# A change to a kernel

A Trainium2 kernel in raw Bass. Each change is traced through the code before it is run; then its result is given, and at the end why.

## The inputs

From the reference program:

~~~python
D_MODEL = 1024
BATCH = 1
SEQ = 2048
DEPTH = 1
N_MIXERS = 4
BLOCK = 128
EPS = 1e-6
SB_HEADS = 16
SB_HEAD_DIM = D_MODEL // SB_HEADS
SB_WIDTH = SB_HEADS * SB_HEAD_DIM
GM_WIDTH = 2 * D_MODEL
GM_CHUNK = 128
GM_GROUPS = 16
CV_WIDTH = 2 * D_MODEL
CV_KERNEL = 31
FX_HEADS = 16
FX_HEAD_DIM = D_MODEL // FX_HEADS
FX_WIDTH = FX_HEADS * FX_HEAD_DIM
kernel_name = "hybrid_sb_gmlp_conv_fox_trunk"
_drawn_inputs = setup_inputs
def setup_inputs(seed: int = 0) -> dict:
    key = jax.random.key(seed)
    ks = iter(jax.random.split(key, 32))
    nA, nB, nC, nD = _layer_counts()
    f32 = jnp.float32
    def nrm(shape, scale):
        return jax.random.normal(next(ks), shape, f32) * scale
    def gain(n, width):
        return 1.0 + nrm((n, width), 0.02)
    d_in = D_MODEL ** -0.5
    return {
        "x": nrm((BATCH, SEQ, D_MODEL), 1.0),
        "a_norm": gain(nA, D_MODEL),
        "a_w_in": nrm((nA, D_MODEL, 4 * SB_WIDTH), d_in),
        "a_w_out": nrm((nA, SB_WIDTH, D_MODEL), SB_WIDTH ** -0.5),
        "b_norm": gain(nB, D_MODEL),
        "b_w_in": nrm((nB, D_MODEL, 3 * GM_WIDTH), d_in),
        "b_v_ln_g": gain(nB, GM_WIDTH),
        "b_v_ln_b": nrm((nB, GM_WIDTH), 0.02),
        "b_w_s": nrm((nB, GM_GROUPS, GM_CHUNK, GM_CHUNK), GM_CHUNK ** -0.5),
        "b_b_s": 1.0 + nrm((nB, GM_GROUPS, GM_CHUNK), 0.1),
        "b_w_out": nrm((nB, GM_WIDTH, D_MODEL), GM_WIDTH ** -0.5),
        "c_norm": gain(nC, D_MODEL),
        "c_w_in": nrm((nC, D_MODEL, 3 * CV_WIDTH), d_in),
        "c_conv_w": nrm((nC, CV_KERNEL, CV_WIDTH), CV_KERNEL ** -0.5),
        "c_conv_b": nrm((nC, CV_WIDTH), 0.02),
        "c_ln_g": gain(nC, CV_WIDTH),
        "c_ln_b": nrm((nC, CV_WIDTH), 0.02),
        "c_w_out": nrm((nC, CV_WIDTH, D_MODEL), CV_WIDTH ** -0.5),
        "d_norm": gain(nD, D_MODEL),
        "d_w_in": nrm((nD, D_MODEL, 4 * FX_WIDTH + FX_HEADS), d_in),
        "d_b_f": 3.0 + nrm((nD, FX_HEADS), 0.5),
        "d_w_out": nrm((nD, FX_WIDTH, D_MODEL), FX_WIDTH ** -0.5),
        "final_norm": 1.0 + nrm((D_MODEL,), 0.02),
    }
def setup_inputs(seed=0):
    import zlib
    import numpy as np
    out = dict(_drawn_inputs(seed))
    spreads = {}
    factors = {'a_norm': 4.658, 'final_norm': 2.825}
    for name, (base, spread) in spreads.items():
        noise = np.random.default_rng([zlib.crc32(name.encode()), seed]).standard_normal(out[name].shape)
        drawn = base * np.exp(spread * noise) if base else spread * noise
        out[name] = __import__('jax').numpy.asarray(drawn.astype(out[name].dtype))
    for name, factor in factors.items():
        out[name] = (out[name] * factor).astype(out[name].dtype)
    return out
~~~

## The kernel

This version passes the check below. Parts that the changes do not touch are left out, as marked.

~~~python
import concourse.bass as bass
from concourse import mybir
from contextlib import ExitStack
F32 = mybir.dt.float32
F32R = mybir.dt.float32r
BF16 = mybir.dt.bfloat16
ALU = mybir.AluOpType
ACT = mybir.ActivationFunctionType
P = 128
S = 2048
D = 1024
H = 16
DH = D // H
KT = D // P
NB = S // P
CH = 512
NC = S // CH
CB = CH // P
EPS = 1e-6
Z_SCALE = DH ** -0.5
F32_BYTES = 4
TILE = KT * P * F32_BYTES
HEAD = S * F32_BYTES
TOP = 229344
AT_W_HI = TOP - TILE
AT_W_LO = TOP - 2 * TILE
AT_KL = AT_W_LO - 3 * HEAD // NC
AT_KH = AT_KL - HEAD
AT_Q = AT_KH - HEAD
AT_DV = AT_Q - HEAD
AT_SPARE = AT_DV - HEAD
AT_GATE1 = AT_SPARE - HEAD
def place(nc, name, shape, dt, offset):
    return nc.alloc_sbuf_tensor_at(name, shape, dt, offset=offset)
def as_f32(ap):
    return ap.bitcast(F32)
def pass_waits(eng, passed):
    eng.sem_inc(passed, 1)
def rms_chain(nc, dve, chain, count, mean_sq, root, recip, tmp):
    def link(ins):
        nonlocal count
        ins.then_inc(chain, 1)
        count = count + 1
        dve.wait_ge(chain, count)
    link(nc.vector.reciprocal(recip, root))
    link(nc.vector.tensor_tensor(tmp, recip, recip, ALU.mult))
    link(nc.vector.tensor_tensor(tmp, tmp, mean_sq, ALU.mult))
    link(nc.vector.tensor_scalar(tmp, tmp, -0.5, 1.5, ALU.mult, ALU.add))
    link(nc.vector.tensor_tensor(recip, recip, tmp, ALU.mult))
    return count
CHAIN = 5
def phase_norm_and_v(nc, x, xT, a_norm, w_v, w_qkg, v_dram, hT_hi, hT_lo, ident, raw, xT_row, s_tile, s_vout, s_zout,
                     tile0_hi, tile0_lo):
    with ExitStack() as ctx:
        def sb(name, shape, dt):
            return ctx.enter_context(nc.sbuf_tensor(name, shape, dt))
        def pb(name):
            return ctx.enter_context(nc.psum_tensor(name, [P, CH], F32))
        def sem(name):
            return ctx.enter_context(nc.semaphore(name))
# ... lines 61 to 97 left out
        QW = KT // 2
# ... lines 99 to 104 left out
                def load_w(n):
                    half, q = n // QW, n % QW
                    sp.dma_start(w_raw[n], w_v[half, :, 2 * q:2 * q + 2, :]).then_inc(s_wraw[n], 16)
                def load_x(s, p, first=False):
                    if not first:
                        sp.wait_ge(s_sumsq, s - 1)
                    sp.dma_start(xt[:, p, :], x[bass.ds(s * P, P), :]).then_inc(s_x[p], 16)
                def load_xT(s, p, first=False):
                    if not first:
                        sp.wait_ge(s_lo, s - 1)
                    sp.dma_start(xT_row[:, p, :], xT[s].rearrange("p k t -> p (k t)")).then_inc(s_xT[p], 16)
# ... lines 116 to 145 left out
            def _(pool):
                nc.gpsimd.memset(ident[:], 0.0).then_inc(s_ident, 1)
                pool.wait_ge(s_ident, 1)
                nc.gpsimd.affine_select(out=ident[:], in_=ident[:], compare_op=ALU.not_equal, fill=1.0, base=0,
                                        pattern=[[-1, P]], channel_multiplier=1).then_inc(s_ident, 1)
                with pool.Fori(0, NB // 2) as i:
                    for p in range(2):
                        pool.wait_ge(s_lo, 2 * i + p + 1)
                        pass_waits(pool, s_passed)
                        nc.gpsimd.tensor_copy(hT_lo[:, :, bass.ts(2 * i + p, P)], as_f32(stg_lo[p][:])).then_inc(s_keep_lo, 1)
            @block.scalar
            def _(act):
                def squares(s, p, first=False):
                    act.wait_ge(s_x[p], 8 * (s - p) + 16)
                    if not first:
                        act.wait_ge(s_sumsq, s)
                    nc.scalar.activation(junk[:], xt[:, p, :], ACT.Square,
                                         accum_out=stat[:, p, 0:1]).then_inc(s_sumsq, 1)
                    act.wait_ge(s_mean, s + 1)
                    nc.scalar.activation(stat[:, p, 2:3], stat[:, p, 1:2], ACT.Sqrt).then_inc(s_root, 1)
                def stage_hi(s, p, first=False):
                    act.wait_ge(s_xn, s + 1)
                    if not first:
                        act.wait_ge(s_v, s - 1)
                        act.wait_ge(s_keep_hi, s - 1)
                    nc.scalar.activation(stg_hi[p][:].rearrange("p k t -> p (k t)"), xT_row[:, p, :],
                                         ACT.Copy).then_inc(s_hi, 1)
                def evacuate(s, p, block_of_s, half, first=False):
                    act.wait_ge(s_v, s + 1)
                    if half == 0:
                        act.wait_ge(s_chain, CHAIN * (s + 1))
                    if not first:
                        act.wait_ge(s_vout[p], 8 * (s - p))
                    nc.scalar.activation(vst[:, p, :], vp[p][:], ACT.Copy,
                                         scale=scale[:, bass.ds(block_of_s, 1)]).then_inc(s_vst, 1)
                    act.wait_ge(s_vst, s + 1)
                    act.dma_start(v_dram[bass.ds(block_of_s * P, P), half * CH:(half + 1) * CH],
                                  vst[:, p, :]).then_inc(s_vout[p], 16)
                def hi_w(n):
                    if QW <= n < 2 * QW - 1:
                        act.wait_ge(s_wused, n - QW + 1)
                    if n == 2 * QW - 1:
                        act.wait_ge(s_v, NB)
                    act.wait_ge(s_wraw[n], 16)
                    nc.scalar.activation(w_hi[:, quarter[n % QW], :], w_raw[n], ACT.Copy).then_inc(s_whi, 1)
# ... lines 191 to 222 left out
                def statistics(s, p):
                    dve.wait_ge(s_sumsq, s + 1)
                    nc.vector.tensor_scalar(stat[:, p, 1:2], stat[:, p, 0:1], 1.0 / D, EPS, ALU.mult, ALU.add).then_inc(s_mean, 1)
                    dve.wait_ge(s_root, s + 1)
                    rms_chain(nc, dve, s_chain, CHAIN * s, stat[:, p, 1:2], stat[:, p, 2:3], scale[:, bass.ds(s, 1)], stat[:, p, 3:4])
                def normed(s, p):
                    dve.wait_ge(s_xT[p], 8 * (s - p) + 16)
                    block = xT_row[:, p, :].rearrange("p (k t) -> p k t", k=KT)
                    nc.vector.tensor_tensor(block, block, norm_col[:].unsqueeze(2).to_broadcast([P, KT, P]),
                                            ALU.mult).then_inc(s_xn, 1)
                def stage_lo(s, p, first=False):
                    if not first:
                        dve.wait_ge(s_keep_lo, s - 1)
                    dve.wait_ge(s_hi, s + 1)
                    nc.vector.tensor_tensor(stg_lo[p][:].rearrange("p k t -> p (k t)"), xT_row[:, p, :],
                                            as_f32(stg_hi[p][:]).rearrange("p k t -> p (k t)"), ALU.subtract).then_inc(s_lo, 1)
                def keep_hi(s, p):
                    nc.vector.tensor_copy(hT_hi[:, :, bass.ds(s * P, P)], as_f32(stg_hi[p][:])).then_inc(s_keep_hi, 1)
                def lo_w(n):
                    dve.wait_ge(s_whi, n + 1)
                    nc.vector.tensor_tensor(w_lo[:, quarter[n % QW], :], w_raw[n],
                                            as_f32(w_hi[:, quarter[n % QW], :]), ALU.subtract).then_inc(s_wlo, 1)
# ... lines 245 to 277 left out
                def reload(s, p, cols):
                    dve.wait_ge(s_v, s - 1)
                    nc.vector.tensor_copy(stg_hi[p][:], as_f32(hT_hi[:, :, cols]))
                    nc.vector.tensor_copy(stg_lo[p][:], as_f32(hT_lo[:, :, cols])).then_inc(s_stage, 1)
# ... lines 282 to 301 left out
                def products(p, ks):
                    for k in ks:
                        for n, (a, b) in enumerate(((stg_hi, w_hi), (stg_hi, w_lo), (stg_lo, w_hi))):
                            last = nc.tensor.matmul(vp[p][:], a[p][:, k, :], b[:, k, :],
                                                    start=(k == 0 and n == 0), stop=(k == KT - 1 and n == 2))
                    return last
                def project(s, p, staged, count, leaves=False, arrives=False):
                    pe.wait_ge(staged, count)
                    pe.wait_ge(s_vst, s - 1)
                    for q in range(QW):
                        if arrives:
                            pe.wait_ge(s_wlo, QW + q + 1)
                        last = products(p, range(2 * q, 2 * q + 2))
                        if leaves and q < QW - 1:
                            last.then_inc(s_wused, 1)
                    last.then_inc(s_v, 1)
# ... lines 318 to 342 left out
def phase_qkg(nc, w_qkg, v_dram, qk_hi, qk_lo, g_dram, dv_dram, hT_hi, hT_lo, raw, scale_row, s_wraw, s_vout,
              s_zout, tile0_hi, tile0_lo, head0, s_chunk, dv_head0, s_dv0, s_out):
    with ExitStack() as ctx:
        def sb(name, shape, dt):
            return ctx.enter_context(nc.sbuf_tensor(name, shape, dt))
        def sem(name):
            return ctx.enter_context(nc.semaphore(name))
# ... lines 350 to 356 left out
        dv = place(nc, "dv_parts", [P, H, 2, DH], F32R, AT_KH)
        pp = [[ctx.enter_context(nc.psum_tensor(f"proj_ps{p}{c}", [P, CH], F32)) for c in range(NC)] for p in range(2)]
        s_whi1 = sem("tile1_hi_ready")
        s_wlo1 = sem("tile1_lo_ready")
        s_whi = sem("w_hi_ready")
        s_wlo = sem("w_lo_ready")
        s_pp = sem("projection_ready")
        s_scaled = sem("projection_scaled")
        s_ohi = sem("out_hi_ready")
        s_olo = sem("out_lo_ready")
        s_passed = sem("waits_passed_qkg")
        s_va = sem("v_loaded")
        s_dif = sem("dv_ready")
        s_dhi = sem("dv_hi_ready")
        s_dlo = sem("dv_lo_ready")
        s_dout = sem("dv_stored")
        NT = 3 * KT
        NQK = 2 * KT
        with nc.Block() as block:
            @block.sync
            def _(sp):
                sp.dma_start(w_raw[:, 0, :, :], w_qkg[2]).then_inc(s_wraw[0], 16)
                sp.wait_ge(s_zout, 16)
                for p in range(2):
                    sp.wait_ge(s_vout[p], 16 * NB)
                sp.dma_start(va[:], v_dram[0:P, :]).then_inc(s_va, 16)
                sp.dma_start(vb[:], v_dram[1:P + 1, :]).then_inc(s_va, 16)
                def load_dv(t):
                    sp.dma_start(va[:], v_dram[bass.ds(t * P, P), :]).then_inc(s_va, 16)
                    sp.dma_start(vb[:], v_dram[bass.ds(t * P + 1, P), :]).then_inc(s_va, 16)
                def store_dv(t):
                    sp.wait_ge(s_dlo, t + 1)
                    pass_waits(sp, s_passed)
                    sp.dma_start(dv_dram[:, :, t, :].rearrange("h p n -> p h n"),
                                 as_f32(dv[:]).rearrange("p h a n -> p h (a n)")).then_inc(s_dout, 16)
                def load(t, p, first=False):
                    if first:
                        sp.wait_ge(s_wlo1, 1)
                    else:
                        sp.wait_ge(s_wlo, t - 1)
                    sp.dma_start(w_raw[:, p, :, :], w_qkg[t + 2]).then_inc(s_wraw[p], 16)
                def half_ready(t, h):
                    sp.wait_ge(s_olo, NC * t + NC // 2 * (h + 1))
                    return slice(h * S // 2, (h + 1) * S // 2)
                def store(t):
                    rows = bass.ds(t * P, P)
                    for h in range(2):
                        cols = half_ready(t, h)
                        sp.dma_start(qk_hi[rows, cols], out_hi[h][:].rearrange("p c n -> p (c n)")).then_inc(s_out[h], 16)
                        sp.dma_start(qk_lo[rows, cols], out_lo[h][:].rearrange("p c n -> p (c n)")).then_inc(s_out[h], 16)
                def store_gate(t):
                    for h in range(2):
                        cols = half_ready(t, h)
                        sp.dma_start(g_dram[bass.ds((t - NQK) * P, P), cols],
                                     out_lo[h][:].rearrange("p c n -> p (c n)")).then_inc(s_out[h], 16)
                for p in range(2):
                    if p == 1:
                        load(p, p, True)
                    store_dv(p)
                    load_dv(p + 1)
                    store(p)
                with sp.Fori(1, NQK // 2 - 1) as i:
                    for p in range(2):
                        load(2 * i + p, p)
                        store_dv(2 * i + p)
                        load_dv(2 * i + p + 1)
                        store(2 * i + p)
                for p in range(2):
                    load(NQK - 2 + p, p)
                    store_dv(NQK - 2 + p)
                    if p == 0:
                        load_dv(NQK - 1)
                    store(NQK - 2 + p)
                for p in range(2):
                    load(NQK + p, p)
                for h in range(2):
                    sp.wait_ge(s_out[h], 32 * NQK)
                sp.wait_ge(s_dout, 16 * NB)
                for j in range(NC):
                    load_chunk(sp, head0, qk_hi, qk_lo, j, s_chunk[j], with_lo=j < NC - 1)
                sp.dma_start(as_f32(dv_head0[:]), dv_dram[0]).then_inc(s_dv0, 16)
                for p in range(2):
                    store_gate(NQK + p)
                with sp.Fori(NQK // 2 + 1, NT // 2 - 1) as i:
                    for p in range(2):
                        load(2 * i + p, p)
                        store_gate(2 * i + p)
                for p in range(2):
                    store_gate(NT - 2 + p)
            @block.gpsimd
            def _(pool):
                def split(t, p):
                    pool.wait_ge(s_wraw[p], 8 * (t - p) + 16)
                    pool.wait_ge(s_pp, NC * (t - 1))
                    pass_waits(pool, s_passed)
                    nc.gpsimd.tensor_copy(w_hi[p][:], w_raw[:, p, :, :]).then_inc(s_whi, 1)
                    pool.wait_ge(s_whi, t - 1)
                    nc.gpsimd.tensor_tensor(w_lo[p][:], w_raw[:, p, :, :], as_f32(w_hi[p][:]), ALU.subtract).then_inc(s_wlo, 1)
                with pool.Fori(1, NT // 2) as i:
                    for p in range(2):
                        split(2 * i + p, p)
            @block.tensor
            def _(pe):
                def tile(t, p, first):
                    if not first:
                        pe.wait_ge(s_wlo, t - 1)
                    elif p == 1:
                        pe.wait_ge(s_wlo1, 1)
                    for c in range(NC):
                        if not first:
                            pe.wait_ge(s_scaled, NC * (t - 2) + c + 1)
                        cols = slice(c * CH, (c + 1) * CH)
                        for k in range(KT):
                            for n, (a, b) in enumerate(((w_hi, hT_hi), (w_hi, hT_lo), (w_lo, hT_hi))):
                                last = nc.tensor.matmul(pp[p][c][:], a[p][:, k, :], b[:, k, cols],
                                                        start=(k == 0 and n == 0), stop=(k == KT - 1 and n == 2))
                        last.then_inc(s_pp, 1)
                for p in range(2):
                    tile(p, p, True)
                with pe.Fori(1, NT // 2) as i:
                    for p in range(2):
                        tile(2 * i + p, p, False)
            @block.scalar
            def _(act):
                def tile_hi(t, func):
                    for c in range(NC):
                        h, n = c // (NC // 2), c % (NC // 2)
                        act.wait_ge(s_scaled, NC * t + c + 1)
                        out = out_hi[h][:, n, :]
                        nc.scalar.activation(out.bitcast(F32R) if func == ACT.Copy else out, out_lo[h][:, n, :],
                                             func).then_inc(s_ohi, 1)
                def dv_hi_of(t, first=False):
                    act.wait_ge(s_dif, t + 1)
                    if not first:
                        act.wait_ge(s_dout, 16 * t)
                    nc.scalar.activation(dv[:, :, 0, :], va[:].rearrange("p (h n) -> p h n", h=H),
                                         ACT.Copy).then_inc(s_dhi, 1)
                act.wait_ge(s_wraw[1], 16)
                nc.scalar.activation(w_hi[1][:], w_raw[:, 1, :, :], ACT.Copy).then_inc(s_whi1, 1)
                for p in range(2):
                    dv_hi_of(p, first=(p == 0))
                    tile_hi(p, ACT.Copy)
                with act.Fori(1, NQK // 2) as i:
                    for p in range(2):
                        dv_hi_of(2 * i + p)
                        tile_hi(2 * i + p, ACT.Copy)
                with act.Fori(NQK // 2, NT // 2) as i:
                    for p in range(2):
                        tile_hi(2 * i + p, ACT.Sigmoid)
            @block.vector
            def _(dve):
                def dv_lo(t):
                    dve.wait_ge(s_dhi, t + 1)
                    nc.vector.tensor_tensor(dv[:, :, 1, :], va[:].rearrange("p (h n) -> p h n", h=H),
                                            as_f32(dv[:, :, 0, :]), ALU.subtract).then_inc(s_dlo, 1)
                def dif(t):
                    dve.wait_ge(s_va, 32 * (t + 1))
                    nc.vector.tensor_tensor(va[:], vb[:], va[:], ALU.subtract).then_inc(s_dif, 1)
                def tile_lo(t, p, op, stores):
                    def second(c):
                        h, n = c // (NC // 2), c % (NC // 2)
                        dve.wait_ge(s_ohi, NC * t + c + 1)
                        nc.vector.tensor_tensor(out_lo[h][:, n, :], out_lo[h][:, n, :], out_hi[h][:, n, :], op).then_inc(s_olo, 1)
                    for c in range(NC):
                        h, n = c // (NC // 2), c % (NC // 2)
                        if stores is not None and n == 0:
                            dve.wait_ge(s_out[h], stores)
                        dve.wait_ge(s_pp, NC * t + c + 1)
                        nc.vector.tensor_tensor(out_lo[h][:, n, :], pp[p][c][:], scale_row[:, c * CH:(c + 1) * CH],
                                                ALU.mult).then_inc(s_scaled, 1)
                        second(c)
                dve.wait_ge(s_whi1, 1)
                nc.vector.tensor_tensor(w_lo[1][:], w_raw[:, 1, :, :], as_f32(w_hi[1][:]), ALU.subtract).then_inc(s_wlo1, 1)
                for p in range(2):
                    dif(p)
                    dv_lo(p)
                    tile_lo(p, p, ALU.subtract, 32 * p if p else None)
                with dve.Fori(1, NQK // 2) as i:
                    for p in range(2):
                        dif(2 * i + p)
                        dv_lo(2 * i + p)
                        tile_lo(2 * i + p, p, ALU.subtract, 64 * i + 32 * p)
                with dve.Fori(NQK // 2, NT // 2) as i:
                    for p in range(2):
                        tile_lo(2 * i + p, p, ALU.mult, 16 * (2 * i + p) + 16 * NQK)
def load_chunk(sp, head, qk_hi, qk_lo, j, loaded, with_hi=True, with_lo=True):
    q_t, kh_t, kl_t = head
    cols = slice(j * CH, (j + 1) * CH)
    for half in range(2):
        rows = slice(half * DH, (half + 1) * DH)
        if with_hi:
            sp.dma_start(as_f32(q_t[rows, cols]), (qk_hi, qk_lo)[half][0:DH, cols]).then_inc(loaded, 16)
            sp.dma_start(as_f32(kh_t[rows, cols]), qk_hi[D:D + DH, cols]).then_inc(loaded, 16)
        if with_lo:
            sp.dma_start(as_f32(kl_t[rows, cols]), qk_lo[D:D + DH, cols]).then_inc(loaded, 16)
def head_steps():
    return [(c, j, r) for c in range(NC) for j in range(c, NC) for r in range(CB)]
STEPS = head_steps()
HS = len(STEPS)
PAIR = 2 * HS
LEAD_SCORES = 9
LEAD_SCAN = 6
LEAD_TURN = 3
RU, RZ, RT, RO = 4, 2, 4, 2
def phase_attention(nc, qk_hi, qk_lo, v_dram, dv_dram, g_dram, w_out, o_hi, o_lo, wo_hi, wo_lo, ident, vT, head0,
                    s_chunk, dv_head0, s_dv, s_gout, s_oout, first_hi, first_lo, gate1, s_gate1):
    with ExitStack() as ctx:
        def sb(name, shape, dt):
            return ctx.enter_context(nc.sbuf_tensor(name, shape, dt))
        def pb(name):
            return ctx.enter_context(nc.psum_tensor(name, [P, CH], F32))
        def sem(name):
            return ctx.enter_context(nc.semaphore(name))
        q_t = [head0[0], sb("q_parts1", [P, S], F32R)]
        kh_t = [head0[1], sb("k_hi_twice1", [P, S], F32R)]
        kl_t = [head0[2], sb("k_lo_twice1", [P, S], F32R)]
        dv_t = [dv_head0, sb("dv_head1", [P, NB, P], F32R)]
        v_first = place(nc, "v_first_rows", [NB, D], F32, AT_SPARE)
        og_hi = place(nc, "first_o_hi", [P, KT, GT], F32, AT_KL)
        og_lo = place(nc, "first_o_lo", [P, KT, GT], F32, AT_DV)
        gate = place(nc, "first_gate", [P, KT, GT], F32, AT_SPARE)
        u_t = [[sb(f"u{n}_{r}", [P, CH], F32) for r in range(CB)] for n in range(RU)]
        rt_hi = [sb(f"r_turned_hi{n}", [P, CH], F32R) for n in range(RT)]
        rt_lo = [sb(f"r_turned_lo{n}", [P, CH], F32R) for n in range(RT)]
        o_st = [sb(f"o_stage{n}", [P, CH], F32) for n in range(RO)]
        wo_raw = place(nc, "w_out_raw", [P, D], F32, TOP - TILE)
        unbroken = sb("unbroken", [P, CH], F32)
        z_ps = [pb(f"z_ps{n}") for n in range(RZ)]
        t_ps = [pb(f"turn_ps{n}") for n in range(RT)]
        o_ps = [pb(f"o_ps{n}") for n in range(RO)]
        s_qk = [sem(f"qk_loaded{p}") for p in range(2)]
        s_const = sem("constants_ready")
        s_z = sem("scores_ready")
        s_u = sem("u_ready")
        s_r = sem("scan_ready")
        s_t = sem("turned")
        s_hi = sem("r_hi_ready")
        s_lo = sem("r_lo_ready")
        s_o = sem("o_ready")
        s_ost = sem("o_evacuated")
        s_vfirst = sem("v_first_loaded")
        s_vturned = sem("v_first_turned")
        s_vT = sem("v_first_ready")
        s_group = [sem(f"first_group_part_loaded{n}") for n in range(2)]
        s_gated = sem("first_group_steps")
        s_passed = sem("waits_passed_attention")
        s_woraw = sem("w_out_raw_loaded")
        s_wohi = sem("w_out_hi_ready")
        s_wolo = sem("w_out_lo_ready")
        NLOAD = 6 * 16
        def score_cols(m):
            c, j, r = STEPS[m % HS]
            return r * P if j == c else 0
        def sigma_block(m):
            c, j, r = STEPS[m % HS]
            return CB - 1 - r if j == c else r
        def turn_width(m):
            c, j, r = STEPS[m % HS]
            return (sigma_block(m) + 1) * P if j == c else CH
        with nc.Block() as block:
            @block.sync
            def _(sp):
                def load(h, p):
                    rows = bass.ds(h * DH, DH)
                    krows = bass.ds(h * DH + D, DH)
                    for half in range(2):
                        part = slice(half * DH, (half + 1) * DH)
                        sp.dma_start(as_f32(q_t[p][part, :]), (qk_hi, qk_lo)[half][rows, :]).then_inc(s_qk[p], 16)
                        sp.dma_start(as_f32(kh_t[p][part, :]), qk_hi[krows, :]).then_inc(s_qk[p], 16)
                        sp.dma_start(as_f32(kl_t[p][part, :]), qk_lo[krows, :]).then_inc(s_qk[p], 16)
                def load_v(h, p):
                    sp.dma_start(as_f32(dv_t[p][:]), dv_dram[h]).then_inc(s_dv[p], 16)
                load_chunk(sp, head0, qk_hi, qk_lo, NC - 1, s_chunk[NC - 1], with_hi=False)
                for h in range(2):
                    sp.wait_ge(s_gout[h], 32 * 2 * KT + 16 * KT)
                sp.dma_start(v_first[:], v_dram[0:S, :].rearrange("(b p) n -> b p n", p=P)[:, 0, :]).then_inc(s_vfirst, 16)
                load(1, 1)
                load_v(1, 1)
                sp.dma_start(gate1[:], g_dram.rearrange("(k p) t -> p k t", p=P)[:, :, GT:2 * GT]).then_inc(s_gate1, 16)
                def store(pairs, g):
                    c, p = g % NC, g // NC
                    sp.wait_ge(s_ost, NC * 2 * pairs + g + 1)
                    pass_waits(sp, s_passed)
                    rows = bass.ds((2 * pairs + p) * DH, DH)
                    sp.dma_start(o_hi[rows, c * CH:(c + 1) * CH], o_st[c % RO][0:DH, :]).then_inc(s_oout[c % RO], 16)
                    sp.dma_start(o_lo[rows, c * CH:(c + 1) * CH], o_st[c % RO][DH:P, :]).then_inc(s_oout[c % RO], 16)
                with sp.Fori(0, H // 2 - 1) as i:
                    for p in range(2):
                        for c in range(NC):
                            store(i, NC * p + c)
                        load(2 * i + 2 + p, p)
                        load_v(2 * i + 2 + p, p)
                def load_group(part, rows):
                    k = slice(rows.start // P, rows.stop // P)
                    for tile, src in ((gate, g_dram), (og_hi, o_hi), (og_lo, o_lo)):
                        sp.dma_start(tile[:, k, :], src[rows, 0:GT].rearrange("(k p) t -> p k t", p=P)).then_inc(s_group[part], 16)
                for g in range(2 * NC):
                    store(H // 2 - 1, g)
                    if g == NC - 1:
                        for n in range(2):
                            sp.wait_ge(s_oout[n], 32 * (H - 1) * NC // 2)
                        load_group(0, slice(0, (KT - 1) * P))
                    if g == NC:
                        sp.wait_ge(s_oout[0], 32 * ((H - 1) * NC // 2 + 1))
                        load_group(1, slice((KT - 1) * P, D))
            @block.gpsimd
            def _(pool):
                nc.gpsimd.memset(unbroken[:], 1.0).then_inc(s_const, 1)
                pool.wait_ge(s_const, 1)
                nc.gpsimd.affine_select(out=unbroken[:], in_=unbroken[:], compare_op=ALU.is_ge, fill=0.0, base=0,
                                        pattern=[[-1, CH]], channel_multiplier=1).then_inc(s_const, 1)
                for k in range(KT):
                    if k:
                        pool.wait_ge(s_wolo, k)
                    pool.dma_start(wo_raw[:], w_out[k * P:(k + 1) * P, :]).then_inc(s_woraw, 16)
                    pool.wait_ge(s_woraw, 16 * (k + 1))
                    nc.gpsimd.tensor_copy(wo_hi[:, k, :], wo_raw[:]).then_inc(s_wohi, 1)
                    pool.wait_ge(s_wohi, k + 1)
                    nc.gpsimd.tensor_tensor(wo_lo[:, k, :], wo_raw[:], as_f32(wo_hi[:, k, :]), ALU.subtract).then_inc(s_wolo, 1)
                done = 0
                def link(ins):
                    nonlocal done
                    done += 1
                    ins.then_inc(s_gated, 1)
                    pool.wait_ge(s_gated, done)
                pool.wait_ge(s_vT, 1)
                for part, k in enumerate((slice(0, KT - 1), slice(KT - 1, KT))):
                    pool.wait_ge(s_group[part], 48)
                    link(nc.gpsimd.tensor_tensor(og_hi[:, k, :], og_hi[:, k, :], og_lo[:, k, :], ALU.add))
                    blocks = og_hi[:, k, :].rearrange("p k (b t) -> p k b t", t=P)
                    start_v = vT[:, k, 0:GB].unsqueeze(3).to_broadcast([P, k.stop - k.start, GB, P])
                    link(nc.gpsimd.tensor_tensor(blocks, blocks, start_v, ALU.add))
                    link(nc.gpsimd.tensor_tensor(og_hi[:, k, :], og_hi[:, k, :], gate[:, k, :], ALU.mult))
                    link(nc.gpsimd.tensor_copy(first_hi[:, k, :], og_hi[:, k, :]))
                    link(nc.gpsimd.tensor_tensor(first_lo[:, k, :], og_hi[:, k, :], as_f32(first_hi[:, k, :]), ALU.subtract))
            def over_pairs(eng, body):
                body(0, True, False)
                with eng.Fori(1, H // 2 - 1) as i:
                    body(i * PAIR, False, False)
                body((H // 2 - 1) * PAIR, False, True)
            @block.tensor
            def _(pe):
                def scores(at, m):
                    p, (c, j, r) = (m // HS) % 2, STEPS[m % HS]
                    lo = score_cols(m)
                    tau = slice(c * CH + r * P, c * CH + (r + 1) * P)
                    sig = slice(j * CH + lo, (j + 1) * CH)
                    out = z_ps[m % RZ][:, 0:CH - lo]
                    nc.tensor.matmul(out, q_t[p][:, tau], kh_t[p][:, sig], start=True, stop=False)
                    nc.tensor.matmul(out, q_t[p][:, tau], kl_t[p][:, sig], start=False, stop=True).then_inc(s_z, 1)
                def scores_waits(at, m, first):
                    p = (m // HS) % 2
                    if first and m < NC * CB:
                        if m % CB == 0:
                            pe.wait_ge(s_chunk[m // CB], NLOAD)
                    elif m % HS == 0:
                        pe.wait_ge(s_qk[p], NLOAD * (at // PAIR + m // PAIR + p))
                    pe.wait_ge(s_u, at + m - RZ + 1)
                def turn(m):
                    c, j, _ = STEPS[m % HS]
                    r = sigma_block(m)
                    unit = (m // CB) % RU
                    for t in range(turn_width(m) // P):
                        lo = t * P if j == c else 0
                        last = nc.tensor.transpose(t_ps[m % RT][:, t * P:(t + 1) * P],
                                                   u_t[unit][t][:, r * P - lo:(r + 1) * P - lo], ident[:])
                    last.then_inc(s_t, 1)
                def scans_for(m):
                    return m - m % CB + CB
                def weigh(m):
                    p, (c, j, r) = (m // HS) % 2, STEPS[m % HS]
                    w = turn_width(m)
                    out = o_ps[c % RO]
                    begin, end = j == c and r == 0, j == NC - 1 and r == CB - 1
                    weights = dv_t[p][:, j * CB + sigma_block(m), :]
                    nc.tensor.matmul(out[:, 0:w], weights, rt_hi[m % RT][:, 0:w], start=begin, stop=False)
                    last = nc.tensor.matmul(out[:, 0:w], weights, rt_lo[m % RT][:, 0:w], start=False, stop=end)
                    if end:
                        last.then_inc(s_o, 1)
                for m in range(LEAD_SCORES):
                    if m % CB == 0:
                        pe.wait_ge(s_chunk[m // CB], NLOAD)
                    if m >= RZ:
                        pe.wait_ge(s_u, m - RZ + 1)
                    scores(0, m)
                for m in range(LEAD_TURN):
                    pe.wait_ge(s_r, scans_for(m))
                    turn(m)
                pe.wait_ge(s_vfirst, 16)
                for k in range(KT):
                    last = nc.tensor.transpose(o_ps[1][:, k * NB:(k + 1) * NB], v_first[:, k * P:(k + 1) * P], ident[0:NB, 0:NB])
                last.then_inc(s_vturned, 1)
                def pair(at, first, last):
                    for n in range(PAIR):
                        if n % HS == 0:
                            pe.wait_ge(s_dv[n // HS], 16 * (at // PAIR + 1))
                        if n + LEAD_SCORES < PAIR or not last:
                            scores_waits(at, n + LEAD_SCORES, first)
                            scores(at, n + LEAD_SCORES)
                        if n + LEAD_TURN < PAIR or not last:
                            pe.wait_ge(s_r, at + scans_for(n + LEAD_TURN))
                            turn(n + LEAD_TURN)
                        pe.wait_ge(s_lo, at + n + 1)
                        weigh(n)
                over_pairs(pe, pair)
            @block.scalar
            def _(act):
                def stick(at, m):
                    w = CH - score_cols(m)
                    act.wait_ge(s_z, at + m + 1)
                    nc.scalar.activation(u_t[(m // CB) % RU][STEPS[m % HS][2]][:, 0:w], z_ps[m % RZ][:, 0:w],
                                         ACT.Sigmoid, scale=-Z_SCALE).then_inc(s_u, 1)
                def hi(at, m):
                    w = turn_width(m)
                    act.wait_ge(s_t, at + m + 1)
                    nc.scalar.activation(rt_hi[m % RT][:, 0:w], t_ps[m % RT][:, 0:w], ACT.Copy).then_inc(s_hi, 1)
                def chunk_end(m):
                    c, j, r = STEPS[m % HS]
                    return NC * (m // HS) + c if j == NC - 1 and r == CB - 1 else None
                def empty(at, g, first):
                    c, pairs = g % NC, at // PAIR
                    act.wait_ge(s_o, NC * 2 * pairs + g + 1)
                    if not (first and g < RO):
                        act.wait_ge(s_oout[c % RO], 32 * (NC * pairs + g // RO))
                    nc.scalar.activation(o_st[c % RO][:], o_ps[c % RO][:], ACT.Copy).then_inc(s_ost, 1)
                for m in range(LEAD_SCAN):
                    stick(0, m)
                for m in range(LEAD_TURN):
                    stick(0, m + LEAD_SCAN)
                    hi(0, m)
                act.wait_ge(s_vturned, 1)
                nc.scalar.activation(vT[:].rearrange("p k b -> p (k b)"), o_ps[1][:, 0:KT * NB], ACT.Copy).then_inc(s_vT, 1)
                def pair(at, first, last):
                    for m in range(LEAD_TURN, PAIR + LEAD_TURN):
                        if m + LEAD_SCAN < PAIR or not last:
                            stick(at, m + LEAD_SCAN)
                        done = chunk_end(m - LEAD_TURN)
                        if done is not None:
                            empty(at, done, first)
                        if m < PAIR or not last:
                            hi(at, m)
                over_pairs(act, pair)
            @block.vector
            def _(dve):
                def scan(at, m):
                    c, j, r = STEPS[m % HS]
                    u = u_t[(m // CB) % RU][r][:, 0:CH - score_cols(m)]
                    start, other, op = 1.0, unbroken[:, 0:CH - score_cols(m)], ALU.max
                    if j != c:
                        other, op = u, ALU.min
                        w = CH - score_cols(m - CB)
                        start = u_t[(m // CB - 1) % RU][r][:, w - 1:w]
                        dve.wait_ge(s_r, at + m - CB + 1)
                    dve.wait_ge(s_u, at + m + 1)
                    nc.vector.tensor_tensor_scan(u, u, other, start, ALU.mult, op).then_inc(s_r, 1)
                def lo(at, m):
                    w = turn_width(m)
                    dve.wait_ge(s_hi, at + m + 1)
                    nc.vector.tensor_tensor(rt_lo[m % RT][:, 0:w], t_ps[m % RT][:, 0:w],
                                            as_f32(rt_hi[m % RT][:, 0:w]), ALU.subtract).then_inc(s_lo, 1)
                dve.wait_ge(s_const, 2)
                for m in range(LEAD_SCAN):
                    scan(0, m)
                def pair(at, first, last):
                    for m in range(PAIR):
                        if m + LEAD_SCAN < PAIR or not last:
                            scan(at, m + LEAD_SCAN)
                        lo(at, m)
                over_pairs(dve, pair)
GB = 2
GT = GB * P
def phase_output(nc, x, final_norm, o_hi, o_lo, g_dram, out, wo_hi, wo_lo, vT, s_oout, first_hi, first_lo, gate1, s_gate1):
    with ExitStack() as ctx:
        def sb(name, shape, dt):
            return ctx.enter_context(nc.sbuf_tensor(name, shape, dt))
        def sem(name):
            return ctx.enter_context(nc.semaphore(name))
        NG = S // GT
# ... lines 835 to 844 left out
        yp = [[[ctx.enter_context(nc.psum_tensor(f"y_ps{p}{b}{f}", [P, CH], F32)) for f in range(2)]
# ... lines 846 to 867 left out
                def load(t, p, with_gate=True):
                    sources = [(oa[:, p], o_hi), (ob[:, p], o_lo)] + [(gt[p][:], g_dram)] * with_gate
                    for tile, src in sources:
                        sp.dma_start(tile, src.rearrange("(k p) t -> p k t", p=P)[:, :, bass.ds(t * GT, GT)]).then_inc(s_in[p], 16)
                def load_x(t, b, first):
                    if not first:
                        sp.wait_ge(s_stored[b], 16 * t)
                    sp.dma_start(xt[:, b, :], x[bass.ds(t * GT + b * P, P), :]).then_inc(s_x[b], 16)
# ... lines 876 to 884 left out
                def ahead(t, p):
                    sp.wait_ge(s_mlo, t - 2)
                    load(t, p)
                    for b in range(GB):
                        load_x(t - 1, b, False)
# ... lines 890 to 939 left out
                def finish(t, p, b):
                    n = GB * t + b
                    dve.wait_ge(s_y, n + 1)
                    dve.wait_ge(s_x[b], 16 * (t + 1))
                    for f in range(2):
                        cols = slice(f * CH, (f + 1) * CH)
                        last = nc.vector.tensor_tensor(xt[:, b, cols], yp[p][b][f][:], xt[:, b, cols], ALU.add)
                    last.then_inc(s_res, 1)
                    norm_block(n, b)
                def finish_last(p, b):
                    n = GB * NG - 1
                    dve.wait_ge(s_x[b], 16 * NG)
                    dve.wait_ge(s_half, 1)
                    nc.vector.tensor_tensor(xt[:, b, 0:CH], yp[p][b][0][:], xt[:, b, 0:CH], ALU.add).then_inc(s_halfres, 1)
                    dve.wait_ge(s_y, n + 1)
                    nc.vector.tensor_tensor(xt[:, b, CH:D], yp[p][b][1][:], xt[:, b, CH:D], ALU.add).then_inc(s_res, 1)
                    dve.wait_ge(s_sumsq, n + 2)
                    nc.vector.tensor_tensor(stat[:, b, 0:1], stat[:, b, 0:1], last_sum[:], ALU.add).then_inc(s_halfres, 1)
                    dve.wait_ge(s_halfres, 2)
                    norm_block(n, b, halves=True)
                def norm_block(n, b, halves=False):
                    dve.wait_ge(s_sumsq, n + 1)
                    nc.vector.tensor_scalar(stat[:, b, 1:2], stat[:, b, 0:1], 1.0 / D, EPS, ALU.mult, ALU.add).then_inc(s_mean, 1)
                    dve.wait_ge(s_root, n + 1)
                    rms_chain(nc, dve, s_chain, CHAIN * n, stat[:, b, 1:2], stat[:, b, 2:3], stat[:, b, 3:4], stat[:, b, 4:5])
                    for cols in (slice(0, CH), slice(CH, D)) if halves else (slice(0, D),):
                        nc.vector.scalar_tensor_tensor(xt[:, b, cols], xt[:, b, cols], stat[:, b, 3:4], norm_row[:, cols],
                                                       ALU.mult, ALU.mult).then_inc(s_out, 1)
# ... lines 968 to 983 left out
                def hi(t, p):
                    act.wait_ge(s_gated, t)
                    nc.scalar.activation(m_hi[p][:], oa[:, p], ACT.Copy).then_inc(s_mhi, 1)
                def finish(t, b, first=False):
                    n = GB * t + b
                    act.wait_ge(s_res, n + 1)
                    if not first:
                        act.wait_ge(s_sumsq, n)
                    nc.scalar.activation(junk[:], xt[:, b, :], ACT.Square, accum_out=stat[:, b, 0:1]).then_inc(s_sumsq, 1)
                    act.wait_ge(s_mean, n + 1)
                    nc.scalar.activation(stat[:, b, 2:3], stat[:, b, 1:2], ACT.Sqrt).then_inc(s_root, 1)
                    act.wait_ge(s_out, n + 1)
                    act.dma_start(out[bass.ds(t * GT + b * P, P), :], xt[:, b, :]).then_inc(s_stored[b], 16)
# ... lines 997 to 1020 left out
def stick_breaking_layer(nc, x, xT, a_norm, w_v, w_qkg, w_out, final_norm, out):
    def scratch(name, shape, dt):
        return nc.dram_tensor(name, shape, dt, kind="Internal").ap()
# ... lines 1024 to 1030 left out
    with ExitStack() as ctx:
        def sem(name):
            return ctx.enter_context(nc.semaphore(name))
        ident = ctx.enter_context(nc.sbuf_tensor("ident", [P, P], F32))
# ... lines 1035 to 1050 left out
        with ExitStack() as projections:
            hT_hi = projections.enter_context(nc.sbuf_tensor("hT_hi", [P, KT, S], F32R))
            hT_lo = projections.enter_context(nc.sbuf_tensor("hT_lo", [P, KT, S], F32R))
            raw = projections.enter_context(nc.sbuf_tensor("w_raw", [P, 2, D], F32))
            xT_row = projections.enter_context(nc.sbuf_tensor("x_T_then_scale_row", [P, 2, D], F32))
# ... lines 1056 to 1060 left out
        vT = ctx.enter_context(nc.sbuf_tensor("v_first_T", [P, KT, NB], F32))
        wo_hi = ctx.enter_context(nc.sbuf_tensor("wo_hi", [P, KT, D], F32R))
        wo_lo = ctx.enter_context(nc.sbuf_tensor("wo_lo", [P, KT, D], F32R))
# ... lines 1064 to 1066 left out
def kernel(**inputs):
# ... lines 1068 to 1084 left out
    args = [nc.dram_tensor(name, a.shape, mybir.dt.from_np(a.dtype), kind="ExternalInput").ap() for name, a in arrays.items()]
    out = nc.dram_tensor("out", (S, D), F32, kind="ExternalOutput").ap()
# ... lines 1087 to 1090 left out
~~~

## The check

Each version is built for the chip and then run in the instruction-level simulator with its race detector on. The run must end, and the outputs must be finite and agree with the reference within bounds. A version can fail by a data race, a semaphore race, a deadlock, NaN or inf, wrong values, a read of memory that it has not written, or a refusal by the build. The simulator fills memory that was never written with NaN and refuses most reads of bytes that still belong to an earlier tile.

## Change 1, to the kernel above

~~~diff
--- before.py
+++ after.py
@@ -554,8 +554,8 @@
 STEPS = head_steps()
 HS = len(STEPS)
 PAIR = 2 * HS
-LEAD_SCORES = 9
-LEAD_SCAN = 6
+LEAD_SCORES = 12
+LEAD_SCAN = 8
 LEAD_TURN = 3
 RU, RZ, RT, RO = 4, 2, 4, 2
 def phase_attention(nc, qk_hi, qk_lo, v_dram, dv_dram, g_dram, w_out, o_hi, o_lo, wo_hi, wo_lo, ident, vT, head0,
~~~

### Trace

1. The diff has one hunk with two constants. `LEAD_SCORES` goes from 9 to 12: it sets how many score products TensorE issues before the first turn, and the offset in `scores(at, n + LEAD_SCORES)`. `LEAD_SCAN` goes from 6 to 8: it sets the ScalarE and VectorE preambles and the offset of `stick` and `scan` in the loops. Touched are, among others, `z_ps` (RZ = 2), `u_t` (RU = 4 units of CB = 4), and `s_z`, `s_u`, `s_r`, `s_t`, `s_chunk`. No shapes, tiles or operands change, so space is unchanged.

2. Sizes: STEPS has 10 (c, j) pairs times 4, so HS = 40 and PAIR = 80. Steps 0..15 are c = 0, j = 0..3.

3. Do the moved scores find their keys loaded? The preamble runs `for m in range(LEAD_SCORES)` with `pe.wait_ge(s_chunk[m // CB], NLOAD)` at m = 0, 4, 8. Steps 8..11 use j = 2, covered by `s_chunk[2]`. In the loop, n = 0 gives step 12, where 12 % 4 == 0 and the wait on `s_chunk[3]` is made, since `first and m < NC * CB` holds. That is covered.

4. Can a longer lead overwrite a `u_t` slot too early? `stick(m)` overwrites the slot of step m-16. In the loop, score m follows `turn(m - 10)` on TensorE, since iteration n issues score n+12 and then turn n+3. The last turn that reads the old group of m = 4G + r is 4G-13 = m-r-13, at or before m-10. The PSUM page of the Trainium skill states that matmuls start and complete in program order, so `s_z` at m+1 implies those turns are done. For m = 16, r = 0, turn 3 is needed and turn 6 is already issued. The carry read by scan(m-12) is covered too: turn(m-10) waited on `scans_for(m-10)`, which is at least m-9 and so includes scan m-12. This slot reuse closes.

5. The rings `t_ps`, `rt_hi`, `rt_lo` depend on `LEAD_TURN`, still 3. Turn m is issued after `weigh(m - 4)`, which waited `s_lo` at m-3, so hi and lo of m-4 have finished. These close as well.

6. Can TensorE reach the end of its preamble? For each m it does `pe.wait_ge(s_u, m - RZ + 1)` when m >= 2. So score 2 needs `s_u` 1, score 8 needs 7, score 9 needs 8, score 10 needs 9 and score 11 needs 10. Only after score 11 comes `for m in range(LEAD_TURN): ... turn(m)`.

7. ScalarE preamble: `for m in range(LEAD_SCAN): stick(0, m)` gives sticks 0..7, and `s_u` reaches 8. Then `for m in range(LEAD_TURN): stick(0, m + LEAD_SCAN); hi(0, m)` gives stick 8, hi 0, stick 9, hi 1, stick 10, hi 2. Stick 8 waits `s_z` at 9, which score 8 supplies; `s_u` becomes 9. Then `hi(0, 0)` does `act.wait_ge(s_t, 1)`.

8. Who raises `s_t`? Only `last.then_inc(s_t, 1)` in `turn`. Turn 0 stands after score 11 on TensorE. Score 10 passes with `s_u` = 9. Score 11 waits for `s_u` = 10, which is stick 9. Stick 9 stands behind hi 0 in ScalarE's program. Hi 0 waits for turn 0, behind score 11. The two engines wait on each other.

9. Could another increment break the circle? `s_u` is raised only in `stick`. VectorE runs scans 0..7, then scan 8 (it needs `s_u` 9, which is present), then `lo(0, 0)` waits `s_hi` 1, which never comes. It raises only `s_r` and `s_lo`, neither of which frees TensorE or ScalarE here. Sync and GpSimd raise neither `s_u` nor `s_t`.

10. Check against the old constants: sticks 0..5, then stick 6, hi 0. Score 8 needed `s_u` 7, supplied by stick 6 before hi 0, so the old preamble had exactly enough. The new one needs sticks 0..9 before turn 0 and has only 0..8, one short.

11. Steady loop, briefly: score n+12 needs stick n+10, in ScalarE's iteration n+2 ahead of `hi(n + 2)`. That needs turn n+1, already issued at iteration n-2. The loop would be consistent; only the preamble closes the circle.

12. Weighing: no race appears before the stop, since only 12 of 16 `u_t` slots are reached and `z_ps` stays guarded by `s_u`. The partly omitted functions cannot raise `s_u` or `s_t`, which are local to `phase_attention`. The forecast is a certain deadlock in the attention preamble: TensorE at score 11 and ScalarE at hi 0.

Verdict before the run: it deadlocks (chance of passing: 2 in 100).

### Result

The version deadlocked.

~~~text
DeadlockException: Deadlock detected!
simulate(): machine quiescent with 53 timeline(s) still parked — deadlock:
  core 0 I-2156: parked on SemWait { wait: SyncWait { sync_type: semaphore, id: 173, ant_name: Some("o_evacuated"), wait_mode: sem_ge_reg, wait_value: None, wait_reg: Some("SP_tmp_2153") }, receive_overhead_ns: 0 }
  core 0 I-2387: parked on SemWait { wait: SyncWait { sync_type: semaphore, id: 176, ant_name: Some("v_first_ready"), wait_mode: sem_ge_imm, wait_value: Some(1), wait_reg: None }, receive_overhead_ns: 8 }
  core 0 I-2446: parked on SemWait { wait: SyncWait { sync_type: semaphore, id: 167, ant_name: Some("u_ready"), wait_mode: sem_ge_imm, wait_value: Some(10), wait_reg: None }, receive_overhead_ns: 29 }
~~~

## Trying a fix

Step 8 found this circle. The message's `u_ready` 10 is TensorE's wait before score 11, which only stick 9 satisfies. The `v_first_ready` 1 is GpSimd's wait and `o_evacuated` sync's, both downstream. Moving `LEAD_SCAN` to 9 puts stick 9 ahead of `hi(0, 0)` and keeps the longer score lead.

~~~diff
--- before.py
+++ after.py
@@ -556,5 +556,5 @@
 PAIR = 2 * HS
 LEAD_SCORES = 12
-LEAD_SCAN = 8
+LEAD_SCAN = 9
 LEAD_TURN = 3
 RU, RZ, RT, RO = 4, 2, 4, 2
~~~

ScalarE now issues sticks 0..9 before `hi(0, 0)`, so `s_u` reaches 10, score 11 passes and turn 0 follows. In the loop score n+12 needs stick n+10, behind hi n and turn n, which is already issued. Slot reuse stays safe: stick m waits for score m, which follows `turn(m - 10)`, while the last old turn is at most m-13 and the carry read by scan(m-12) is covered as in step 4. A race hidden by the early stop is the remaining risk, and a small one. Chance of passing: 93 in 100.

The patched version passed the check.

The run confirms that the preamble passes and that the loop holds with leads 12, 9 and 3; the patched version was not run on a chip. The patch cures the fault: it reorders the work of ScalarE and VectorE and loosens no wait. It gives up no part of the change, since `LEAD_SCORES` stays 12, and it lengthens the lead of `stick` and `scan` by one more step. Lowering `LEAD_SCORES` to 11 would also make the two preamble counts equal, at 9, but it would give up one step of the score lead.

## Why change 1 failed

The deciding rule is in the code: the preamble's scores need `LEAD_SCORES` - `RZ` sticks, here `LEAD_SCORES` - 2, before the first turn, and `LEAD_SCAN` + 1 sticks precede the first `hi`. Before the change both counts were 7. A chip would hang too: the Trainium skill's page on debugging hangs lists unsatisfiable semaphore waits as a cause.

The trace in hindsight. The forecast was right, and steps 6 to 8 decided it. Step 10's count of one stick short agrees with the message and with the pass after one more stick was moved ahead of `hi(0, 0)`.

Step 12 is false in "only 12 of 16 `u_t` slots are reached": sticks 0..8 run, so 9 slots are written. Its conclusion that no race appears before the stop still holds, since no `u_t` slot is reused by then.

The patched version keeps the score lead of 12 for which step 4 traced the slot reuse, and it ran that loop to the end without a race. No second fault showed.

To carry over. When the lead constants of a software pipeline change, count for the preamble how many producer steps the first engine demands before its first turn, and how many the second engine issues before it waits for that turn; a consistent steady loop does not cover this.
